# A change to a kernel

A Trainium2 kernel in raw Bass. Each change is traced through the code before it is run; then its result is given, and at the end why.

## The inputs

From the reference program:

~~~python
D_MODEL = 2048
BATCH = 1
SEQ = 256
DEPTH = 1
CHUNK = 64
Q_BLOCK = 128
SB_HEADS = 8
SB_HEAD_DIM = 128
D_SB = SB_HEADS * SB_HEAD_DIM
D_CONV = D_MODEL // 2
CONV_WIDTH = 31
D_FF = 4 * D_MODEL
EPS = 1e-6
IN_SPLITS = (D_SB, D_SB, D_SB, D_CONV, D_CONV, D_MODEL, D_MODEL)
D_IN = sum(IN_SPLITS)
MEM_LEN = 256
RMS_EPS = 1e-6
DN_HEAD_DIM = 128
DN_WIDTH = D_MODEL // 2
DN_HEADS = DN_WIDTH // DN_HEAD_DIM
DN_CONV = 4
DN_CHUNK = 64
RW_HEAD_DIM = 64
RW_WIDTH = D_MODEL - DN_WIDTH
RW_HEADS = RW_WIDTH // RW_HEAD_DIM
RW_DECAY_LORA = 64
RW_AAA_LORA = 64
RW_GATE_LORA = 128
RW_GN_EPS = 64e-5
DN_COLS = 4 * DN_WIDTH + 2 * DN_HEADS
RW_COLS = 3 * RW_WIDTH + RW_DECAY_LORA + RW_AAA_LORA + RW_GATE_LORA
IN_COLS = DN_COLS + RW_COLS
XA_HEADS = 4
XA_HEAD_DIM = 128
XA_WIDTH = XA_HEADS * XA_HEAD_DIM
FFN_HIDDEN = 4 * D_MODEL
_drawn_inputs = setup_inputs
def setup_inputs(seed=0):
    out = dict(first_inputs(seed))
    for name, value in second_inputs(seed + 1).items():
        if name != "x":
            out[name + "_2"] = value
    return out
def setup_inputs(seed=0):
    import zlib
    import numpy as np
    out = dict(_drawn_inputs(seed))
    spreads = {}
    factors = {'g_conv_ln': 3.865,
     'b_conv_ln': 4.654,
     'g_post_mix': 3.362,
     'g_pre_mlp': 3.772,
     'g_post_mlp': 4.06,
     'mix_norm_w_2': 4.854,
     'dn_norm_w_2': 64.0,
     'rw_w2_2': 64.0,
     'rw_a0_2': 5.393,
     'rw_a2_2': 5.964,
     'rw_k_k_2': 64.0,
     'rw_k_a_2': 8.0,
     'rw_ln_w_2': 175.908,
     'rw_ln_b_2': 200.0,
     'xa_norm_w_2': 42.911,
     'mem_norm_w_2': 43.053,
     'ffn_norm_w_2': 35.328,
     'final_norm_w_2': 21.082}
    for name, (base, spread) in spreads.items():
        noise = np.random.default_rng([zlib.crc32(name.encode()), seed]).standard_normal(out[name].shape)
        drawn = base * np.exp(spread * noise) if base else spread * noise
        out[name] = jnp.asarray(drawn.astype(out[name].dtype))
    for name, factor in factors.items():
        out[name] = (out[name] * factor).astype(out[name].dtype)
    return out
~~~

## The kernel

This version passes the check below. Parts that the changes do not touch are left out, as marked.

~~~python
from contextlib import ExitStack
import numpy as np
import concourse.bass as bass
from concourse import mybir
F32 = mybir.dt.float32
F32R = mybir.dt.float32r
ALU = mybir.AluOpType
ACT = mybir.ActivationFunctionType
AX = mybir.AxisListType
P = 128
T = 256
D = 2048
DT = D // P
EPS = 1e-6
PAD = 4
COLS = T + PAD
# ... lines 17 to 40 left out
HALF = P // 2
DN_H, RW_H, RW_D = 8, 16, 64
RW_DECAY = float(np.exp(-0.5))
XA_H, XA_D = 4, 128
def constants():
    i = np.arange(P)
    later = (i[:, None] >= i[None, :]).astype(np.float32)
    before = (i[:, None] < i[None, :]).astype(np.float32)
    big = np.where(before > 0, 0.0, -1e30).astype(np.float32)
    incl = (i[:, None] <= i[None, :]).astype(np.float32)
# ... lines 51 to 62 left out
class Gemm:
# ... lines 64 to 66 left out
        self.tokens = kind in ("tokens", "tokens add")
# ... lines 68 to 83 left out
    def before(self, t):
# ... lines 85 to 93 left out
    def done(self, ins, name, r=0):
        self.n += 1
        assert self.at(name, r) == self.n, (name, r, self.names[(self.n - 1) % len(self.names)])
        ins.then_inc(self.sem, 1)
    def wait(self, eng, name, r=0):
        eng.wait_ge(self.sem, self.at(name, r))
# ... lines 100 to 103 left out
def build_program(nc, a, out):
    plan = Plan()
    ctx = ExitStack()
    with ctx:
        base = 16640
        top = [base]
        def at(name, shape, dt, offset=None):
            size = 4 * int(np.prod(shape[1:]))
            if offset is None:
                offset = top[0]
                top[0] += (size + 31) // 32 * 32
            return nc.alloc_sbuf_tensor_at(name, shape, dt, offset=offset)
        def sem(name):
            return ctx.enter_context(nc.semaphore(name))
# ... lines 118 to 120 left out
        half = at("half", [P, 2, T], F32)
# ... lines 122 to 126 left out
        xa = at("xa", [P, DT, 2 * T], F32R)
        xb_at = top[0]
        xb = at("xb", [P, DT, 2 * T], F32R)
        work_at = top[0]
        work = at("work", [P, 64, COLS], F32)
# ... lines 132 to 139 left out
        def const(name):
            return cst[:, CONSTS.index(name), :]
        def v1(name, i=0):
            return vec[:, V1[name] + i:V1[name] + i + 1]
        pg = ctx.enter_context(nc.psum_tensor("pg", [P, 2, 2, 2 * T], F32))
        p4 = ctx.enter_context(nc.psum_tensor("p4", [P, 4, 512], F32))
# ... lines 146 to 195 left out
        def dve_link(ins):
            seq["dve"] += 1
            ins.then_inc(dve_seq, 1)
            nc.vector.wait_ge(dve_seq, seq["dve"])
# ... lines 200 to 203 left out
        def run_blocks(eng, n, unroll, body, after=None, each=None):
# ... lines 205 to 220 left out
        def load_weights(sp, g, part=0):
# ... lines 222 to 234 left out
            def block(i, v):
                first = sp.snap(g.n0 + (i * g.unroll + v) * g.bw) if not isinstance(i, int) else g.n0 + (i * g.unroll + v) * g.bw
                for j in range(g.groups):
# ... lines 238 to 240 left out
                    sp.dma_start(wide(raw[:, slot]) if g.tokens else raw[:, slot],
                                 w[:, k:k + g.kg, bass.ds(first, g.bw)]).then_inc(raw_in[slot], 16)
            run_blocks(sp, g.blocks, g.unroll, block)
        def split_hi_one(act, g, j):
# ... lines 245 to 247 left out
            nc.scalar.activation(hi[:, slot], raw[:, slot], ACT.Copy).then_inc(hi_ready, 1)
# ... lines 249 to 252 left out
        def split_hi(act, g, i, v, each=None, left=0):
            for j in range(g.groups - left):
# ... lines 255 to 257 left out
                nc.scalar.activation(hi[:, slot, :, 0:g.tiles * P], raw[:, slot, :, 0:g.tiles * P], ACT.Copy).then_inc(hi_ready, 1)
                if each:
                    each()
        def take_half(act, g, i, v):
# ... lines 262 to 267 left out
            if g.bias is None:
                nc.scalar.activation(half[:, 0:g.tiles, :], pg[:, par, 0:g.tiles, T:2 * T], ACT.Copy).then_inc(half_out, 1)
# ... lines 270 to 275 left out
        def gemm_act(act, g, after=None, follows=None, each=None, left=0, after_first=False):
# ... lines 277 to 297 left out
        def evacuate(dve, g, i, v):
# ... lines 299 to 324 left out
            dve.wait_ge(half_out, g.h0 + g.before(t) + 1)
            if g.kind == "store":
                nc.vector.tensor_tensor(place, psum, half[:, :, :], ALU.add).then_inc(evacuated, 1)
                return
            own = g.sum0 + g.before(t) + 1
            if g.kind in ("add", "mult"):
                nc.vector.tensor_tensor(half[:, :, :], psum, half[:, :, :], ALU.add).then_inc(summed, 1)
# ... lines 332 to 335 left out
            if g.kind == "scaled":
                nc.vector.tensor_tensor(half[:, :, :], psum, half[:, :, :], ALU.add).then_inc(summed, 1)
# ... lines 338 to 351 left out
            nc.vector.tensor_tensor(sq[:, :, :], psum, half[:, :, :], ALU.add).then_inc(summed, 1)
# ... lines 353 to 364 left out
        def gemm_dve(dve, g, after=None, follows=None, each=None, left=0, ahead=None):
# ... lines 366 to 395 left out
        def gemm_pe(pe, g, after=None, x_tiles=None, of=None, each=None, begun=0):
# ... lines 397 to 451 left out
        def first_act(act, j):
            act.wait_ge(resid_in[j], 16)
            for k in range(4 * j, 4 * j + 4):
                nc.scalar.activation(xb[:, k, 0:T], resid[:, k], ACT.Copy, scale=v1("g_pre_mix", k)).then_inc(first_hi, 1)
# ... lines 456 to 465 left out
        def square_tile(act, n, k, src, off, tile0):
            if n or k >= 2:
                act.wait_ge(norm_used, DT * n + k - 1)
            nc.scalar.activation(sq[:, k % 2], src[:, tile0 + k, off:off + T], ACT.Square).then_inc(norm_sq, 1)
        def norm_act(act, n, src, off, tile0, ready, k0=0):
# ... lines 471 to 534 left out
        def norm_total(pe, n):
            pe.wait_ge(norm_used, DT * (n + 1))
            nc.tensor.matmul(ps[0][:, 0:T], lhsT=const("ones"), rhs=sq_sum[:, :], start=True, stop=True).then_inc(norm_sum, 1)
# ... lines 538 to 542 left out
        def token_squares(m, tokens=range(2)):
# ... lines 544 to 604 left out
        def resid_turn_act(act):
            for q in range(4):
                act.wait_ge(acc_turned, 4 + q + 1)
                nc.scalar.activation(acc[:, :, 2 * q:2 * q + 2, PAD:COLS],
                                     turned_bank(q).rearrange("p t (n c) -> p t n c", n=2), ACT.Copy).then_inc(acc_added, 1)
# ... lines 610 to 619 left out
        def norm_split_act(act, m, x, tmp=half, k0=0, k1=DT):
            for k in range(k0, k1):
                act.wait_ge(norm_nx, DT * m + k + 1)
                nc.scalar.activation(x[:, k, 0:T], tmp[:, k % 2], ACT.Copy).then_inc(norm_hi, 1)
        def gained_act(act, n, m, gain, k):
            nc.scalar.activation(xa[:, k, 0:T], resid[:, k], ACT.Copy, scale=gain(k)).then_inc(norm_hi, 1)
# ... lines 626 to 671 left out
        def norm_split_dve(dve, m, x, src, off, tile0, gain, x_tiles, tmp=half, k0=0, k1=DT):
# ... lines 673 to 689 left out
        def y_weight_act(act, k, weight):
            y = work[:, YS + k, PAD:COLS]
            nc.scalar.activation(y, y, ACT.Copy, scale=weight(k)).then_inc(y_weighted, 1)
# ... lines 693 to 711 left out
        def y_scale_dve(dve, e, q, n):
# ... lines 713 to 715 left out
            nc.vector.tensor_tensor(y4(q), y4(q), root[:, None, :].to_broadcast([P, 4, T]), ALU.mult).then_inc(y_ready, 1)
# ... lines 717 to 727 left out
        def next_act(act, e, n, q, weight):
            if not e:
                wait_added(act, e, q)
            for k in range(4 * q, 4 * q + 4):
                if e:
                    act.wait_ge(acc_tile, k + 1)
                nc.scalar.activation(xa[:, k, 0:T], resid[:, k], ACT.Copy, scale=weight(k)).then_inc(norm_hi, 1)
# ... lines 735 to 780 left out
        def att_pe(pe, m):
# ... lines 782 to 792 left out
            if m % 2 == 0:
# ... lines 794 to 803 left out
                nc.tensor.transpose(ps[2][:, P:T], v[:, P:T], const("ident")).then_inc(att_vp, 1)
# ... lines 805 to 810 left out
        def att_act(act, m):
            h = m // 2
            if m % 2 == 0 and h > 0:
                act.wait_ge(att_o, h)
                nc.scalar.activation(xb[:, h - 1, 0:T], ps[3][:, 0:T], ACT.Copy).then_inc(att_hi, 1)
            if h >= SB_H:
                return
            if m % 2 == 0:
# ... lines 819 to 821 left out
                nc.scalar.activation(vt[:, :, :], ps[2][:, 0:T].rearrange("p (a b) -> p a b", a=2),
                                     ACT.Copy).then_inc(att_vt, 1)
# ... lines 824 to 830 left out
        def att_dve(dve, m):
# ... lines 832 to 838 left out
            if m % 2 == 0:
# ... lines 840 to 846 left out
                nc.vector.tensor_tensor(diag(la), diag(la), both("before"), ALU.mult).then_inc(att_sp, 1)
# ... lines 848 to 869 left out
        def ln_act(act, m):
# ... lines 871 to 883 left out
            if m == 5:
                act.wait_ge(ln_f, 1)
                nc.scalar.activation(xb[:, 8:16, 0:T], conv_y, ACT.Copy).then_inc(ln_hi, 1)
# ... lines 887 to 914 left out
        def merge_act(act, m):
            if m >= 0:
                act.wait_ge(merged, m + 1)
                nc.scalar.activation(pair(xa, m), pair(gates(TGS), m), ACT.Copy).then_inc(merged_hi, 1)
        def merge_dve(dve, m):
            if m >= 1:
                dve.wait_ge(merged_hi, m)
                nc.vector.tensor_tensor(pair(xa, m - 1, T, 2 * T), pair(gates(TGS), m - 1),
                                        pair(xa, m - 1).bitcast(F32), ALU.subtract).then_inc(x_ready, 2)
# ... lines 924 to 935 left out
        DQ, DK, DV, DZ, RR, RK, RV, RL, RG, GA, GB = 0, 8, 16, 24, 32, 40, 48, 56, 57, 58, 59
# ... lines 937 to 948 left out
        for p in range(FF_PIECES):
            ff2 += [Gemm(plan, f"w1_{p}", a["ffn_w1_2"], D, p * D, D, xa, "relu2", (xb, 0, 0), norm=6),
                    Gemm(plan, f"w2_{p}", a["ffn_w2_2"], D, 0, D, xb, "tokens add", (acc, 0, PAD), k0=p * D)]
        def over(name, shape, region, byte):
            start = {"xa": xa_at, "xb": xb_at, "work": work_at}[region]
            return at(name, shape, F32, start + byte)
        masks = over("masks", [P, LEVELS, HALF], "work", 60 * COLS * 4)
# ... lines 956 to 958 left out
        dn_xx = over("dn_xx", [P, 2, 2, 4, HALF], "xb", 4096 * 2)
        dn_xt = slot("dn_xt", 3)
        dn_nm, dn_tt = (over(f"dn_{x}", [P, 8, HALF], "xb", 4096 * n) for n, x in ((4, "nm"), (5, "tt")))
# ... lines 962 to 973 left out
        rw_c = over("rw_c", [P, 16, P + 1], "work", 8 * COLS * 4)
        rw_ep = over("rw_ep", [P, 16, P + 1], "work", 0)
        rw_em = over("rw_em", [P, 16, P + 1], "work", 16 * COLS * 4)
        rw_d = over("rw_d", [P, 8, T], "work", 24 * COLS * 4)
        rw_bn = rw_d
        rw_kf = over("rw_kf", [P, 8, T], "work", 0)
        rw_vt = over("rw_vt", [P, 8, 2, P], "work", 8 * COLS * 4)
        rw_bt = over("rw_bt", [P, 8, P], "work", 16 * COLS * 4)
        rw_kt = over("rw_kt", [P, 8, P], "work", 16 * COLS * 4 + 4096)
        rw_tt = over("rw_tt", [P, 8, HALF], "work", GA * COLS * 4)
        rw_bt2 = over("rw_bt2", [P, 4, P], "work", 0)
        rw_kt2 = over("rw_kt2", [P, 4, P], "work", 2048)
        rw_cut = over("rw_cut", [P, 2, HALF], "work", 4096)
        rw_sf = over("rw_sf", [P, 2, RW_D], "work", 6656)
        rw_kk = over("rw_kk", [P, 8, T], "xb", 16384)
        rw_a = over("rw_a", [P, 8, T], "xb", 16384 + 8192)
        rw_lw = [over("rw_lw0", [P, 512], "xb", 18432), over("rw_lw1", [P, 512], "xb", 22528)]
        rw_nm = [over(f"rw_nm{c}", [P, 8, HALF], "xa", 2048 * c) for c in range(2)]
        rw_rh = over("rw_rh", [P, 2, RW_D], "xa", 4096)
        rw_sa = [over(f"rw_sa{q}", [P, 2, RW_D], "xa", 4608 + 512 * q) for q in range(4)]
        rw_sa_odd = over("rw_sa_odd", [P, 2, RW_D], "work", 7168)
        sa_of = lambda r, q: rw_sa_odd if r % 2 and not q else rw_sa[q]
        rw_s = [over(f"rw_s{q}", [P, 2, RW_D], "xa", 6656 + 512 * q) for q in range(3)]
        rw_xx = [over(f"rw_xx{c}", [P, 2, 2, 4, HALF], "xa", byte) for c, byte in enumerate((8192, 12288, 28672))]
# ... lines 998 to 1004 stand in the diff
        xv = over("xv", [P, 4, 2, P], "work", 16 * COLS * 4 + 16384)
        inv_pe = [x + s_ for l in range(LEVELS) for x in ([f"t{l}", f"u{l}"] if l else ["t0"]) for s_ in "ab"]
        inv_dve = ["m0a", "m0b", "m1a", "u0a", "m1b", "u0b"]
# ... lines 1008 to 1011 left out
        LOW, HIGH = slice(0, HALF), slice(HALF, P)
        half4 = lambda n: ps[n][:, 0:T].rearrange("p (b c) -> p b c", b=4)
        upper4 = lambda n: ps[2 * n][:, T:2 * T].rearrange("p (b c) -> p b c", b=4)
        update = lambda n: p4[:, 2 * n:2 * n + 2, T:T + P].rearrange("p x (b c) -> p x b c", b=4)
# ... lines 1016 to 1019 left out
        def both_alternate(xx, n, l):
            run = 1 << l
            whole = xx[:, n]
            return bass.AP(tensor=whole.tensor, offset=whole.offset,
# ... lines 1024 to 1115 left out
        class Trio:
            def __init__(self, name, pe, dve, act, pool=None):
                self.pool = Steps(sem(f"{name}_pool"), pool) if pool else None
                self.pe, self.dve, self.act = (Steps(sem(f"{name}_{e}"), x) for e, x in
                                               (("pe", pe), ("dve", dve), ("act", act)))
# ... lines 1121 to 1212 left out
            L2.dve.done(nc.vector.tensor_tensor(k, k, l2_rn[:, 1:8:2], ALU.mult), "done", b)
# ... lines 1214 to 1233 left out
        def gates_dve(dve):
            blocks_out(dve, g_gab)
            dve.wait_ge(masks_in, 32)
            GT.act.wait(dve, "beta")
# ... lines 1238 to 1257 left out
        def gates_pe(pe):
            yield from skip(5)
            GT.dve.wait(pe, "g")
            GT.act.wait(pe, "beta")
# ... lines 1262 to 1269 left out
            GT.pe.done(nc.tensor.matmul(ps[3][:, 0:16], lhsT=const("incl"), rhs=gt[:, 0:16], start=True, stop=True), "gc")
# ... lines 1271 to 1285 left out
        def dn_pe(pe, r):
            H = 4 * r
# ... lines 1288 to 1354 left out
        def dn_act(act, r):
            H = 4 * r
# ... lines 1357 to 1366 left out
            for n, (hh, c) in enumerate(units):
                beta = gt[:, 16 + 8 * c + H + hh:16 + 8 * c + H + hh + 1]
# ... lines 1369 to 1387 left out
        def dn_dve(dve, r):
            H = 4 * r
# ... lines 1390 to 1479 left out
        rw_r, rw_k, rw_v = (work[:, t:t + 8, PAD:COLS] for t in (RR, RK, RV))
        RP = Trio("rwp", ["wa0", "wa1", "kk", "bonus", "bt", "vt01", "vt23", "b2"],
                  ["scan0", "scan1", "sc", "k", "kk", "ba", "alpha", "beta", "bonus", "kappa", "rho", "bn", "bn3"],
# ... lines 1483 to 1487 left out
        ctok = lambda x, a_: x[:, :, a_:a_ + P].rearrange("p (j c) t -> p j c t", c=2)
        jc = lambda x: x.rearrange("p j (c t) -> p j c t", c=2)
        pg8 = pg[:, :, :, :].rearrange("p a b (c t) -> p (a b c) t", c=2)
        pgq = lambda n: pg[:, n].rearrange("p a (b c) -> p (a b) c", b=4)
        def shift_dve(dve, g, first, shifted, m):
            dve.wait_ge(evacuated, g.b0 + m + 3)
            t0 = first + 2 * m
            dve_link(nc.vector.tensor_tensor(shift_d[:, :, :], work[:, t0:t0 + 2, PAD - 1:COLS - 1],
                                             work[:, t0:t0 + 2, PAD:COLS], ALU.subtract))
            for j in range(2):
                x = work[:, t0 + j, PAD:COLS]
                ins = nc.vector.scalar_tensor_tensor(out=x, in0=shift_d[:, j], scalar=v2("rw_mu_2", t0 - RR + j), in1=x,
                                                     op0=ALU.mult, op1=ALU.add)
            ins.then_inc(shifted, 1)
            dve.wait_ge(shifted, m + 1)
        def lora_act(act):
            act.wait_ge(l_shifted, 1)
            nc.scalar.activation(work[0:64, RL, PAD:COLS], work[0:64, RL, PAD:COLS], ACT.Tanh)
            RP.act.done(nc.scalar.activation(work[:, RG, PAD:COLS], work[:, RG, PAD:COLS], ACT.Sigmoid), "tanh")
        vt_of = lambda m, n: rw_vt[:, 2 * m:2 * (m + n)].rearrange("p j c t -> p (j c) t")
        def rw_turn_pe(out, x, odd):
            if not odd:
                return nc.tensor.transpose(out, x, const("ident"))
            for p, h in enumerate((LOW, HIGH)):
                ins = nc.tensor.matmul(out[h], lhsT=x[:, (HIGH, LOW)[p]], rhs=const("ident"), start=True, stop=True)
            return ins
# ... lines 1514 to 1518 left out
        def rwp_pe(pe):
# ... lines 1520 to 1522 left out
            for h in range(2):
                if h:
                    RP.act.wait(pe, "wa0")
                for j in range(4):
                    for n, half_ in enumerate((slice(0, 64), slice(64, P))):
# ... lines 1528 to 1535 left out
            yield from skip(13)
            RP.act.wait(pe, "max")
            RP.dve.wait(pe, "bonus")
            RP.pe.done(eight("ones_head", rw_d), "bonus")
            yield from skip(2)
            RP.act.wait(pe, "bonus")
            RP.dve.wait(pe, "kappa")
            for n, src in enumerate((rw_a, rw_k)):
                for j in range(8):
                    ins = rw_turn_pe(p4[:, 2 * n + j // 4, (j % 4) * P:(j % 4 + 1) * P], src[:, j, 0:P], j % 2)
            RP.pe.done(ins, "bt")
            yield
            RP.act.wait(pe, "kt")
            mat(pe, "ba", 0)
            yield
        def rwp_act(act):
            def gates_in(h):
                RP.pe.wait(act, f"wa{h}")
                for j in range(4):
# ... lines 1555 to 1557 left out
                    ins = nc.scalar.activation(rw_a[:, i], all4[:, 4 + j], ACT.Sigmoid, bias=v2("rw_a0_2", i))
# ... lines 1559 to 1567 left out
            for j in range(8):
                ins = nc.scalar.activation(rw_kk[:, j], rw_k[:, j], ACT.Copy, scale=v2("rw_k_k_2", j))
# ... lines 1570 to 1572 left out
            RP.act.done(nc.scalar.activation(rw_d[:, :, :], rw_kk[:, :, :], ACT.Square), "sq")
# ... lines 1574 to 1599 left out
            RP.act.done(nc.scalar.activation(rw_kt[:, :, :], quad(2), ACT.Copy), "kt")
            ba_act(act, 0)
            yield
        def rwp_dve(dve):
            def scan(h):
                RP.act.wait(dve, f"wa{h}")
                for c in range(8 * h, 8 * h + 8):
                    ins = nc.vector.tensor_tensor_scan(rw_c[:, c, 1:P + 1], const("ones"), rw_c[:, c, 1:P + 1], 0.0, ALU.mult,
# ... lines 1608 to 1617 left out
            dve_link(nc.vector.tensor_copy(rw_mid, rw_c[:, :, 64]))
            RP.dve.done(nc.vector.tensor_tensor(rw_c[:, :, :], rw_c[:, :, :], rw_mid[:, :, None].to_broadcast([P, 16, P + 1]),
# ... lines 1620 to 1622 left out
            RP.dve.done(nc.vector.tensor_tensor(rw_k, rw_k, rw_kf[:, :, :], ALU.mult), "k")
            yield from skip(4)
            RP.act.wait(dve, "root")
            RP.dve.done(nc.vector.tensor_tensor(rw_kk[:, :, :], rw_kk[:, :, :], rw_d[:, :, :], ALU.mult), "kk")
            yield
            RP.dve.wait(dve, "kk")
            RP.dve.done(nc.vector.tensor_tensor(rw_a[:, :, :], rw_a[:, :, :], rw_kk[:, :, :], ALU.mult), "ba")
            yield
            RP.act.wait(dve, "ep")
            RP.dve.wait(dve, "ba")
            RP.dve.done(nc.vector.tensor_tensor(jc(rw_kk[:, :, :]), jc(rw_kk[:, :, :]), ctok(rw_ep, 0), ALU.mult), "alpha")
            yield
            RP.dve.done(nc.vector.tensor_tensor(jc(rw_a[:, :, :]), jc(rw_a[:, :, :]), ctok(rw_em, 1), ALU.mult), "beta")
            yield
            dve.wait_ge(r_shifted, 4)
            RP.dve.wait(dve, "k")
            for j in range(8):
                ins = nc.vector.scalar_tensor_tensor(out=rw_d[:, j], in0=rw_r[:, j], scalar=v2("rw_r_k_2", j), in1=rw_k[:, j],
                                                     op0=ALU.mult, op1=ALU.mult)
            RP.dve.done(ins, "bonus")
            yield
            dve_link(nc.vector.tensor_tensor(fac, rw_ep[:, 0:16:2, P], rw_em[:, 1:16:2, 0], ALU.mult))
            RP.dve.wait(dve, "bonus")
            RP.dve.done(nc.vector.tensor_tensor(jc(rw_k), jc(rw_k), ctok(rw_em, 1), ALU.mult), "kappa")
            yield
            RP.dve.done(nc.vector.tensor_tensor(jc(rw_r), jc(rw_r), ctok(rw_ep, 1), ALU.mult), "rho")
            yield from skip(6)
# ... lines 1650 to 1667 stand in the diff
        halves = (LOW, HIGH)
        by_half = [(2 * p + o, c) for p in range(2) for c in range(2) for o in range(2)]
        unit = lambda hh, c: 4 * (hh % 2) + 2 * (hh // 2) + c
        place = lambda r, hh: (2 * r + hh // 2, halves[hh % 2])
# ... lines 1672 to 1679 stand in the diff
        r_psum = lambda q: pg[:, 0, :, T:T + RW_D] if q else r0_psum
        y_psum = lambda p: p4[:, 2 * p + 1, 0:T].rearrange("p (j c t) -> p j c t", j=2, c=2)
        rw_update = lambda n: p4[:, 2 * n, T:T + P].rearrange("p (b c) -> p b c", b=4)
        def rw_inverse_pe(pe, r):
            x = rw_xx[r % 3]
            for l in range(1, TOP):
                for s_, (n, four) in FOUR.items():
# ... lines 1687 to 1693 left out
                    for m in range(4):
                        for h in halves:
# ... lines 1696 to 1699 left out
                for s_, (n, four) in FOUR.items():
# ... lines 1701 to 1703 left out
                    for m in range(4):
                        for h in halves:
# ... lines 1706 to 1713 left out
        def rw_inverse_act(act, r):
            for l in range(1, TOP):
                for s_, (n, four) in FOUR.items():
# ... lines 1717 to 1719 left out
                    RW.act.done(nc.scalar.activation(rw_tt[:, four], half4(2 * n), ACT.Copy), f"t{l}{s_}", r)
# ... lines 1721 to 1739 left out
        def rw_start_dve(dve, r):
            RB.act.wait(dve, "ba", r)
            RX.done(nc.vector.tensor_tensor(rw_xx[r % 3][:, :, 1], mat_of(rw_ba[r % 2]),
                                            masks[:, 0, None, None, :].to_broadcast([P, 2, 4, HALF]), ALU.mult), "cut", r)
        def rw_turned_dve(dve, r):
            x = rw_xx[r % 3]
            RX.wait(dve, "cut", r)
            RX.done(nc.vector.tensor_tensor(x[:, :, 1], masks[:, LEVELS - 1, None, None, :].to_broadcast([P, 2, 4, HALF]),
                                            x[:, :, 1], ALU.subtract), "eye", r)
# ... lines 1749 to 1763 stand in the diff
            j, hb = place(r, hh)
            return h, rw_vt[h, j, q // 2, hb]
        def from_values_pe(r, q):
            for hh in range(4):
                h, v = values(r, q, hh)
                ins = nc.tensor.matmul(r_psum(q)[h, hh % 2], lhsT=rw_ka[r % 2][h, unit(hh, q // 2)], rhs=v,
                                       start=True, stop=(not q))
            RT.pe.done(ins, f"k{q}" if q else "r0", r)
        def sa_pe(r, q):
            for hh in range(4):
                h = halves[part_of(hh, q)]
                ins = nc.tensor.matmul(sa_psum[h, hh % 2], lhsT=rw_xx[r % 3][h, hh % 2, 1, 2 * (hh // 2) + q // 2],
                                       rhs=rw_rh[h, hh % 2], start=True, stop=True)
            RT.pe.done(ins, f"sa{q}", r)
        def state_pe(r, q):
            for hh in range(4):
                h, v = values(r, q, hh)
                j, hb = place(r, hh)
                out = s_psum[hb, hh // 2]
                b, k = ((x[h, j // 2, hb] for x in (rw_bt2, rw_kt2)) if q == 2 else (x[h, j, hb] for x in (rw_bt, rw_kt)))
                nc.tensor.matmul(out, lhsT=b, rhs=sa_of(r, q)[h, hh % 2], start=True, stop=False)
                ins = nc.tensor.matmul(out, lhsT=k, rhs=v, start=False, stop=True)
            RT.pe.done(ins, f"s{q + 1}", r)
        def from_state_pe(pe, r, q):
            RT.pe.wait(pe, f"k{q}", r)
            for hh in range(4):
                j, hb = place(r, hh)
                ins = nc.tensor.matmul(r_psum(q)[halves[part_of(hh, q)], hh % 2], lhsT=rw_kk[hb, j, tokens(q)],
                                       rhs=rw_s[q - 1][hb, hh // 2], start=False, stop=True)
            RT.pe.done(ins, f"r{q}", r)
        def y_of(hh, q):
            return y_psum(part_of(hh, q))[halves[hh % 2], hh // 2, q // 2]
        def y_values_pe(r):
            for q in range(4):
                for hh in range(4):
                    h, v = values(r, q, hh)
                    ins = nc.tensor.matmul(y_of(hh, q), lhsT=v, rhs=rw_kr[r % 2][h, unit(hh, q // 2)], start=(not q), stop=False)
            RT.pe.done(ins, "v", r)
        def y_state_pe(pe, r):
            RT.pe.wait(pe, "v", r)
            for q in range(1, 4):
                for hh in range(4):
                    j, hb = place(r, hh)
                    ins = nc.tensor.matmul(y_of(hh, q), lhsT=rw_s[q - 1][hb, hh // 2], rhs=RHO[hb, j, tokens(q)],
                                           start=False, stop=False)
            RT.pe.done(ins, "rho", r)
# ... lines 1810 to 1820 stand in the diff
            RW.dve.wait(pe, f"u{TOP - 1}b", r)
            RT.act.wait(pe, "r0", r)
# ... lines 1823 to 1834 stand in the diff
            from_state_pe(pe, r, 1)
            yield
            RT.act.wait(pe, "r1", r)
            sa_pe(r, 1)
            if r < 2:
                mat(pe, "ba", r + 2)
            yield
# ... lines 1842 to 1848 stand in the diff
            from_state_pe(pe, r, 2)
            if r:
                RY.act.wait(pe, "y", r - 1)
            y_values_pe(r)
            yield
            RT.act.wait(pe, "r2", r)
            sa_pe(r, 2)
            if r < 3:
                mat(pe, "ka", r + 1)
            yield
# ... lines 1859 to 1865 stand in the diff
            from_state_pe(pe, r, 3)
            yield
            RT.act.wait(pe, "r3", r)
# ... lines 1869 to 1875 stand in the diff
            blocks_out(pe, g_rv)
            turn_v_pe(pe, 0, pg[:, 1, 0])
            RP.pe.done(turn_v_pe(pe, 1, pg[:, 1, 1]), "vt01")
            yield from skip(3)
            RP.act.wait(pe, "vt01")
            turn_v_pe(pe, 2, pg[:, 1, 0])
            RP.pe.done(turn_v_pe(pe, 3, pg[:, 1, 1]), "vt23")
            mat(pe, "ba", 1)
            yield from skip(3)
            RP.act.wait(pe, "vt23")
            for n, src in enumerate((rw_a, rw_k)):
                for j in range(8):
# ... lines 1888 to 1898 stand in the diff
        def rw_pe(pe, r):
            if not r:
                RP.dve.wait(pe, "rho")
# ... lines 1902 to 1906 left out
                y_sa_pe(pe, r)
        def ba_act(act, r):
            RB.pe.wait(act, "ba", r)
# ... lines 1910 to 1916 stand in the diff
            for p in range(2):
                out = bass.AP(tensor=tile.tensor, offset=tile.offset + p * HALF,
                              ap=[tile.ap[0], [COLS + HALF * (1 - 2 * p), 2], [P, 2], [1, HALF]])
                ins = nc.scalar.activation(out, y_psum(p), ACT.Copy)
            RY.act.done(ins, "y", r)
        def tail_act(act, r):
            def rh(q):
                RT.pe.wait(act, f"r{q}", r)
                RT.act.done(nc.scalar.activation(rw_rh[:, :, :], r_psum(q), ACT.Copy, scale=-1.0), f"r{q}", r)
            def sa(q):
                RT.pe.wait(act, f"sa{q}", r)
                RT.act.done(nc.scalar.activation(sa_of(r, q)[:, :, :], sa_psum, ACT.Copy), f"sa{q}", r)
# ... lines 1929 to 1934 left out
            RT.pe.wait(act, "s1", r)
            RT.act.done(nc.scalar.activation(rw_s[0][:, :, :], s_psum, ACT.Copy), "s1", r)
            yield
            rh(1)
            RT.act.wait(act, "s1", r)
            for j in range(2):
                ins = nc.scalar.activation(rw_sf[:, j], rw_s[0][:, j], ACT.Copy, scale=fac[:, 2 * r + j:2 * r + j + 1])
            RT.act.done(ins, "s1f", r)
# ... lines 1943 to 1955 left out
        def rw_act(act, r, tails):
            for i, _ in enumerate(rw_inverse_act(act, r)):
                if r:
                    next(tails[r - 1])
                elif i in (1, 4):
                    name = "vt01" if i == 1 else "vt23"
                    RP.pe.wait(act, name)
                    RP.act.done(nc.scalar.activation(vt_of(i // 4 * 2, 2), pgq(1), ACT.Copy), name)
                elif i == 7:
                    RP.pe.wait(act, "b2")
                    for n, (name, x) in enumerate((("b2", rw_bt2), ("k2", rw_kt2))):
                        RP.act.done(nc.scalar.activation(x[:, :, :], pg[:, 1, n].rearrange("p (a b) -> p a b", a=4), ACT.Copy),
                                    name)
                if i == 3 and r < 3:
                    ba_act(act, r + 1)
                if i == 9:
                    next(tails[r])
            if r == 3:
# ... lines 1974 to 1986 stand in the diff
                RT.act.wait(dve, "s1f", r)
                for j in range(2):
                    ins = nc.vector.scalar_tensor_tensor(out=rw_s[1][:, j], in0=s_psum[:, j], scalar=fac[:, 2 * r + j:2 * r + j + 1],
                                                         in1=rw_sf[:, j], op0=ALU.mult, op1=ALU.add)
            else:
                RT.dve.wait(dve, "s2", r)
# ... lines 1993 to 2006 stand in the diff
                    RP.dve.done(nc.vector.tensor_tensor(rw_bn[:, 6:8], rw_bn[:, 6:8], rw_v[:, 6:8], ALU.mult), "bn3")
                if i == 4:
# ... lines 2009 to 2029 stand in the diff
                    ins = nc.vector.tensor_scalar(rw_bn[:, j], rw_bn[:, j], v2("rw_ln_b_2", j), None, ALU.add)
                dve_link(ins)
        def rw_pool(pool, r):
            if not r:
                pool.wait_ge(slab_used, last_slab(g_rv) + RING)
            RB.act.wait(pool, "ba", r)
            for l in range(1, TOP):
                for s_, (n, four) in FOUR.items():
# ... lines 2038 to 2041 left out
                    RW.pool.done(nc.gpsimd.tensor_tensor(rw_nm[l % 2][:, four], rw_ba[r % 2][:, four], mask(l),
                                                         ALU.mult), f"m{l}{s_}", r)
        RN = Trio("rwn", ["mean", "var", "gate"], ["mid", "y1", "y3", "y4", "lo"], ["sq", "ln", "root", "hi"])
        def rwn_pe(pe):
            RY.act.wait(pe, "y", 3)
            RN.pe.done(eight("ones_head", rw_r), "mean")
# ... lines 2048 to 2249 left out
        def _(pool):
# ... lines 2251 to 2271 left out
            RY.act.wait(pool, "y", 3)
# ... lines 2273 to 2279 left out
        def _(act):
# ... lines 2281 to 2398 left out
            for h in range(2):
                x = outs[:, 0, 4 * h:4 * h + 4]
                nc.scalar.activation(x, x, ACT.Copy, scale=token_inv[:, 0:1]).then_inc(out_act, 1)
        @block.vector
        def _(dve):
# ... lines 2404 to 2406 left out
            nc.vector.memset(half[:, :, :], 0.0).then_inc(half_zero, 1)
# ... lines 2408 to 2652 left out
~~~

## The check

Each version is built for the chip and then run in the instruction-level simulator with its race detector on. The run must end, and the outputs must be finite and agree with the reference within bounds. A version can fail by a data race, a semaphore race, a deadlock, NaN or inf, wrong values, a read of memory that it has not written, or a refusal by the build. The simulator fills memory that was never written with NaN and refuses most reads of bytes that still belong to an earlier tile.

## Change 1, to the kernel above

~~~diff
--- before.py
+++ after.py
@@ -998,7 +998,9 @@
         rw_ba = [over(f"rw_ba{c}", [P, 8, HALF], "xa", 16384 + 2048 * c) for c in range(2)]
         rw_ka = [sq[:, :, :].rearrange("p a (b c) -> p (a b) c", c=HALF), over("rw_ka", [P, 8, HALF], "xa", 20480)]
         rw_kr = [over(f"rw_kr{c}", [P, 8, HALF], "xa", 22528 + 2048 * c) for c in range(2)]
-        rw_br = [over("rw_br0", [P, 8, HALF], "work", 4608), over("rw_br1", [P, 8, HALF], "xa", 26624)]
+        rw_br = [over("rw_br0", [P, 8, HALF], "work", 4608), over("rw_br1", [P, 8, HALF], "xa", 26624),
+                 half[:, :, :].rearrange("p a (b c) -> p (a b) c", c=HALF)]
+        rw_wide = over("rw_wide", [P, 4096 + 40 * COLS], "xb", 16384)
         rw_g2 = over("rw_g2", [P, 1024], "xa", 20480)
         xs = over("xs", [P, 8, T], "work", 16 * COLS * 4)
         xp = over("xp", [P, 8, T], "work", 16 * COLS * 4 + 8192)
@@ -1650,18 +1652,23 @@
             RP.act.wait(dve, "bonus")
             dve.wait_ge(v_shifted, 3)
             RP.dve.done(nc.vector.tensor_tensor(rw_bn[:, 0:6], rw_bn[:, 0:6], rw_v[:, 0:6], ALU.mult), "bn")
+            for n, name in enumerate(("before", "incl")):
+                for h in halves:
+                    ins = nc.vector.tensor_copy(rw_cut[h, n], const(name)[h, h])
+            dve_link(ins)
             rw_start_dve(dve, 0)
+            br_dve(dve, 0)
             rw_turned_dve(dve, 0)
             yield
         TOP = LEVELS - 1
         RHO = work[:, RR:RR + 8, PAD:COLS]
-        MATS = {"ba": (rw_a, rw_kk), "ka": (rw_k, rw_kk), "kr": (rw_k, RHO), "br": (rw_a, RHO)}
+        MATS = {"ba": rw_a, "ka": rw_k}
         RW = Trio("rw", [f"{x}{l}{s_}" for l in range(1, TOP) for x in "tu" for s_ in "ab"],
                   [f"{x}{l}{s_}" for l in range(1, TOP) for x in ("uv" if l + 1 < TOP else "u") for s_ in "ab"],
                   [f"t{l}{s_}" for l in range(1, TOP) for s_ in "ab"], [f"m{l}{s_}" for l in range(1, TOP) for s_ in "ab"])
         RX = Steps(sem("rw_x0"), ["cut", "eye", "x0"])
-        RB = Trio("rw_ba", ["ba"], ["none"], ["ba"])
-        RM = Trio("rw_mats", ["ka", "kr", "br"], ["ka", "kr", "br"], ["none"])
+        RB = Trio("rw_ba", ["ba"], ["br"], ["ba"])
+        RM = Trio("rw_mats", ["ka"], ["ka", "kr"], ["none"])
         RT = Trio("rw_tail", ["r0", "sa0", "s1", "k1", "r1", "sa1", "s2", "k2", "r2", "v", "sa2", "s3", "k3", "r3", "sa3", "rho"],
                   ["s2", "s3"], ["r0", "sa0", "s1", "r1", "s1f", "sa1", "r2", "sa2", "r3", "sa3"])
         RY = Trio("rw_y", ["y"], ["none"], ["y"])
@@ -1672,8 +1679,8 @@
         part_of = lambda hh, q: (q % 2) ^ (hh // 2)
         tokens = lambda q: slice(q * HALF, (q + 1) * HALF)
         mat_of = lambda x: x[:, :, :].rearrange("p (n m) c -> p n m c", n=2)
-        mat_psum = pg[:, 0, :, 0:T].rearrange("p n (m c) -> p n m c", m=4)
-        ba0_psum = p4[:, 2:4, 0:T].rearrange("p n (m c) -> p n m c", m=4)
+        score_psum = lambda r, name, k: (p4[:, 2:4] if name == "ba" and not r else pg[:, 0]).rearrange(
+            "p n (m x c) -> p n m x c", m=4, x=2)[:, :, :, k]
         sa_psum = pg[:, 1, 0, 0:P].rearrange("p (n c) -> p n c", n=2)
         r0_psum = pg[:, 1, 1, 0:P].rearrange("p (n c) -> p n c", n=2)
         s_psum = pg[:, 1, :, T:T + RW_D]
@@ -1749,15 +1756,21 @@
             RX.wait(dve, "eye", r)
             RX.done(nc.vector.transpose(x[:, :, 0].rearrange("p n b c -> p n (b c)"), x[:, :, 1].rearrange("p n b c -> p n (b c)")),
                     "x0", r)
+        def alpha_rho(hb, j, q):
+            alpha = rw_wide[hb, j * T + q * HALF:j * T + (q + 1) * HALF]
+            rho = 4096 + (RR + j) * COLS + PAD + q * HALF
+            return bass.AP(tensor=alpha.tensor, offset=alpha.offset,
+                           ap=[alpha.ap[0], [rho - j * T - q * HALF, 2], [1, HALF]])
         def mat(pe, name, r):
-            left, right = MATS[name]
-            bank = mat_psum if r or name != "ba" else ba0_psum
+            left = MATS[name]
+            bank = p4[:, 2:4] if name == "ba" and not r else pg[:, 0]
             for hh, c in by_half:
                 j, hb = place(r, hh)
+                m = 2 * (hh // 2) + c
                 for p, h in enumerate(halves):
-                    t = tokens(2 * c + (p ^ (hh // 2)))
-                    ins = nc.tensor.matmul(bank[h, hh % 2, 2 * (hh // 2) + c], lhsT=left[hb, j, t], rhs=right[hb, j, t],
-                                           start=True, stop=True)
+                    q = 2 * c + (p ^ (hh // 2))
+                    ins = nc.tensor.matmul(bank[h, hh % 2, m * P:(m + 1) * P].rearrange("p (x c) -> p x c", x=2),
+                                           lhsT=left[hb, j, tokens(q)], rhs=alpha_rho(hb, j, q), start=True, stop=True)
             (RB if name == "ba" else RM).pe.done(ins, name, r)
         def values(r, q, hh):
             h = halves[part_of(hh, q)]
@@ -1810,11 +1823,11 @@
         def y_sa_pe(pe, r):
             RT.act.wait(pe, "sa3", r)
             RT.pe.wait(pe, "rho", r)
-            RM.dve.wait(pe, "br", r)
+            RB.dve.wait(pe, "br", r)
             for q in range(4):
                 for hh in range(4):
                     h = halves[part_of(hh, q)]
-                    ins = nc.tensor.matmul(y_of(hh, q), lhsT=sa_of(r, q)[h, hh % 2], rhs=rw_br[r % 2][h, unit(hh, q // 2)],
+                    ins = nc.tensor.matmul(y_of(hh, q), lhsT=sa_of(r, q)[h, hh % 2], rhs=rw_br[r % 3][h, unit(hh, q // 2)],
                                            start=False, stop=(q == 3))
             RY.pe.done(ins, "y", r)
         def tail_pe(pe, r):
@@ -1823,12 +1836,9 @@
             sa_pe(r, 0)
             if r:
                 y_sa_pe(pe, r - 1)
-            RM.dve.wait(pe, "kr", r)
-            mat(pe, "br", r)
             yield
             RT.act.wait(pe, "sa0", r)
             state_pe(r, 0)
-            RM.dve.wait(pe, "br", r)
             from_values_pe(r, 1)
             yield
             RT.act.wait(pe, "s1", r)
@@ -1842,7 +1852,7 @@
             RT.act.wait(pe, "sa1", r)
             state_pe(r, 1)
             if r < 2:
-                RB.act.wait(pe, "ba", r + 2)
+                RB.dve.wait(pe, "br", r + 2)
             from_values_pe(r, 2)
             yield
             RT.dve.wait(pe, "s2", r)
@@ -1859,7 +1869,7 @@
             RT.act.wait(pe, "sa2", r)
             state_pe(r, 2)
             if r < 3:
-                RM.dve.wait(pe, "ka", r + 1)
+                RM.dve.wait(pe, "kr", r + 1)
             from_values_pe(r, 3)
             yield
             RT.dve.wait(pe, "s3", r)
@@ -1869,7 +1879,6 @@
             sa_pe(r, 3)
             y_state_pe(pe, r)
             if r < 3:
-                mat(pe, "kr", r + 1)
                 from_values_pe(r + 1, 0)
             yield
         def beside_first_pe(pe):
@@ -1888,11 +1897,10 @@
                     ins = nc.tensor.matmul(pg[halves[j % 2], 1, n, (j // 2) * P:(j // 2 + 1) * P],
                                            lhsT=src[:, j, tokens(2)], rhs=const("ident"), start=True, stop=True)
             RP.pe.done(ins, "b2")
-            RB.act.wait(pe, "ba", 1)
+            RB.dve.wait(pe, "br", 1)
             mat(pe, "ka", 0)
             yield from skip(3)
             RM.dve.wait(pe, "ka", 0)
-            mat(pe, "kr", 0)
             RP.act.wait(pe, "k2")
             from_values_pe(0, 0)
             yield
@@ -1910,7 +1918,7 @@
             if r >= 2:
                 RW.pool.wait(act, f"m{TOP - 1}b", r - 2)
                 RX.wait(act, "cut", r - 2)
-            RB.act.done(nc.scalar.activation(mat_of(rw_ba[r % 2]), mat_psum if r else ba0_psum, ACT.Copy), "ba", r)
+            RB.act.done(nc.scalar.activation(mat_of(rw_ba[r % 2]), score_psum(r, "ba", 0), ACT.Copy), "ba", r)
         def y_out_act(act, r):
             RY.pe.wait(act, "y", r)
             tile = work[:, RR + 2 * r, PAD:COLS]
@@ -1974,13 +1982,15 @@
                 rest_of(tails[r])
                 y_out_act(act, r)
         def mat_dve(dve, name, to, cut, r):
-            RM.pe.wait(dve, name, r)
-            RM.dve.done(nc.vector.tensor_tensor(mat_of(to), mat_psum, rw_cut[:, cut, None, None, :].to_broadcast([P, 2, 4, HALF]),
-                                                ALU.mult), name, r)
+            RM.pe.wait(dve, "ka", r)
+            RM.dve.done(nc.vector.tensor_tensor(mat_of(to), score_psum(r, "ka", cut),
+                                                rw_cut[:, cut, None, None, :].to_broadcast([P, 2, 4, HALF]), ALU.mult), name, r)
         def br_dve(dve, r):
-            if r >= 2:
-                RY.pe.wait(dve, "y", r - 2)
-            mat_dve(dve, "br", rw_br[r % 2], 1, r)
+            if r == 3:
+                RY.pe.wait(dve, "y", 0)
+            RB.act.wait(dve, "ba", r)
+            RB.dve.done(nc.vector.tensor_tensor(mat_of(rw_br[r % 3]), score_psum(r, "ba", 1),
+                                                rw_cut[:, 1, None, None, :].to_broadcast([P, 2, 4, HALF]), ALU.mult), "br", r)
         def state_dve(dve, r, q):
             RT.pe.wait(dve, f"s{q + 1}", r)
             if q == 1:
@@ -1993,14 +2003,7 @@
                 ins = nc.vector.tensor_tensor(rw_s[2][:, :, :], s_psum, rw_s[1][:, :, :], ALU.add)
             RT.dve.done(ins, f"s{q + 1}", r)
         def rw_dve(dve, r):
-            if not r:
-                for n, name in enumerate(("before", "incl")):
-                    for h in halves:
-                        ins = nc.vector.tensor_copy(rw_cut[h, n], const(name)[h, h])
-                dve_link(ins)
             for i, _ in enumerate(rw_inverse_dve(dve, r)):
-                if i == 0 and r:
-                    br_dve(dve, r - 1)
                 if i == 1 and not r:
                     shift_dve(dve, g_rv, RV, v_shifted, 3)
                 if i == 3 and not r:
@@ -2009,21 +2012,20 @@
                     if r:
                         state_dve(dve, r - 1, 1)
                     if r < 3:
+                        br_dve(dve, r + 1)
                         rw_start_dve(dve, r + 1)
                 if i == 6:
                     if r >= 2:
                         RT.pe.wait(dve, "k3", r - 2)
                     mat_dve(dve, "ka", rw_ka[r % 2], 0, r)
+                    if r >= 2:
+                        RT.pe.wait(dve, "v", r - 2)
+                    mat_dve(dve, "kr", rw_kr[r % 2], 1, r)
                 if i == 7 and r:
                     state_dve(dve, r - 1, 2)
                 if i == 8 and r < 3:
                     rw_turned_dve(dve, r + 1)
-                if i == 9:
-                    if r >= 2:
-                        RT.pe.wait(dve, "v", r - 2)
-                    mat_dve(dve, "kr", rw_kr[r % 2], 1, r)
             if r == 3:
-                br_dve(dve, r)
                 state_dve(dve, r, 1)
                 state_dve(dve, r, 2)
                 for j in range(8):
~~~

### Trace

1. Hunks in order.
- 998: third `rw_br` buffer, a view of `half`; `rw_wide` from xb+16384 reaching into `work`.
- 1650: `rw_cut` copies move into `rwp_dve`; `br_dve(dve, 0)` added; RB.dve gets "br", RM.pe keeps only "ka".
- 1672: `score_psum` slices of whole banks `p4[:, 2:4]` or `pg[:, 0]`.
- 1749: `alpha_rho`; `mat` writes 128 columns per unit, filling both banks.
- 1810: `y_sa_pe` waits on RB.dve "br", reads `rw_br[r % 3]`.
- 1823: `mat(pe, "br")` and waits RM.dve "kr", "br" removed.
- 1842, 1859: waits become RB.dve "br" r+2 and RM.dve "kr" r+1.
- 1869, 1888: `mat(pe, "kr")` removed; wait becomes RB.dve "br" 1.
- 1910: `ba_act` reads slice 0.
- 1974, 1993, 2009: `mat_dve`, `br_dve` rewritten; "kr" moves to i==6, `br_dve(r + 1)` to i==4.

2. Is `alpha_rho` addressed correctly? xb holds 16·512·4 = 32768 bytes and `work_at` follows it. `rw_wide` element 4096 is therefore work byte 0, and element 0 is `rw_kk`. For j=3, q=2, alpha starts at 896 and rho = 4096+35·260+4+128 = 13328, so the step is 12432. For j=0 the step is 12420, for j=7 12448. All are below 32768, which the Trainium skill (SBUF) gives as the step that fails. The last element, 4096+39·260+4+255 = 14495, lies inside the row of 14496. Every later dim stays in its partition, so x=0 is alpha and x=1 is RHO.

3. Output layout. `bank[h, hh % 2, m*128:(m+1)*128]` split x=2 matches `(m x c)` in `score_psum`, and `mat_of` gives n=hh%2, m, as `unit` does. Each matmul is a closed group of 128 fp32 columns, inside one bank. "br" uses cut 1 on the "ba" scores, "ka" cut 0 and "kr" cut 1 on the "ka" scores, the same four products as the old MATS.

4. `rw_cut` now written earlier. It is work bytes 4096 to 4608, inside `rw_ep` (0 to 8256) and `rw_kf`; `rw_br0` (4608 to 6656) likewise. The DVE reads `rw_ep` last in "rho". Later it waits RP.act "bonus", behind RP.pe "bonus", behind RP.act "max" and RP.dve "bonus", which followed `RP.dve.wait(dve, "k")`. `RP.act.wait(dve, "ep")` covers the ScalarE write. Is the read in "rho" finished before the copies? Both are on the DVE queue, and the copies stand behind `dve.wait_ge(v_shifted, 3)`, which likely covers it. `dve_link(ins)` then orders the copies before `br_dve(0)`.

5. `mat ba 0` now reads RHO. It is issued in `rwp_pe` after `RP.dve.wait(pe, "kappa")` and `RP.act.wait(pe, "kt")`. RHO is rewritten in place by the step after kappa: `tensor_tensor(jc(rw_r), jc(rw_r), ctok(rw_ep, 1))`, "rho". The printed `RP.dve.wait(pe, "rho")` stands in `rw_pe`, after `rwp_pe`. Before the change RHO was first read by `mat kr 0`, behind that wait. Does anything order "rho" before `mat ba 0`? The chain: "kt" needs PE "bt", which needs ACT "bonus" and DVE "kappa"; ACT "bonus" follows PE "bonus", which needs DVE "bonus" (count 9). In the DVE list kappa is 10 and rho is 11. No printed wait on this chain reaches 11. The `rwp_act` lines 1574 to 1599 are left out, as are 1528 to 1535.

6. A hint in the printed layout bears on those lines. `rw_kt` sits at work 16·COLS·4+4096, inside `rw_em`, last read by "kappa"; `rw_ep`, read by "rho", is at work 0. ScalarE's writes of `rw_bt`, `rw_kt` need only kappa, which "bt" carries. `rw_bn` is `rw_d`, written by ACT "bonus" after PE "bonus" read it; "rho" touches neither. So no printed buffer gives ScalarE a reason to wait for rho before "kt". On the printed lines, a PE read of work tiles 32 and 33 is unordered with the DVE write "rho". In time the write likely ends before 16 turns plus two copies do, so values may be right, but no printed wait links them.

7. p4 banks for round 0. `mat ba 0` now overwrites all of p4[2:4], after "kt" read `quad(2)`. `br_dve(0)` reads them after `RB.act.wait(dve, "ba", 0)`, so ScalarE and DVE do not share a bank. The next PE writers are the inverse (`half4(2n)`, `rw_update` in p4 banks 0 and 2) and `y_psum` in banks 1, 3. `br_dve(0)` precedes `rw_turned_dve(0)` on the DVE queue, whose "x0" feeds the inverse; the inverse's waits are left out.

8. pg[:, 0] with whole banks. `r_psum(q)` at columns 256 to 320 is now overwritten by `mat`. In the tail of r=0: `RT.act.wait "r1"` precedes `mat ba 2`; `from_values_pe(0, 2)` follows the wait on "br" 2, which follows ACT "ba" 2. `mat ka 1` follows ACT "r2", and `from_values_pe(0, 3)` follows "kr" 1, counted after "ka" 1. `from_values_pe(r, 1)` lost its wait: the last DVE reader is "kr" r. For r≥1, "kr" r was waited in tail r−1. For r=0, tail 0 waits `RW.dve u{TOP-1}b`, issued after i==6 on DVE if the inverse ends past that index, as i==8 and i==9 indicate. ACT "r3" of r−1 was waited before `sa_pe(r−1, 3)`. `mat ba 1` follows `blocks_out(pe, g_rv)`, and `mat ka 0` follows "br" 1. This step holds.

9. Semaphore counts. RB.dve "br": r=0 in `rwp_dve`, then 1, 2, 3 at i==4 of rounds 0, 1, 2, giving counts 1 to 4. RM.dve alternates ka, kr: 1,2 up to 7,8. Could "br" r+2 deadlock? It needs ACT "ba" r+2 at i==3 of round r+1, the dependency the old wait had, and DVE passes `state_dve(r, 1)` first. That needs PE "s2" of tail r, issued by `state_pe(r, 1)` before the wait on "br" r+2, so it is reachable. `br_dve(3)` waits y0, issued in tail 1 step 0, before round 2's i==4.

10. `rw_br` slots. r=0,1,2 use slots 0,1,2; r=3 reuses slot 0 behind `RY.pe.wait(dve, "y", 0)`. Slot 2 is `half`, 512 floats, the right size; g_rv's evacuation finished earlier on the DVE, and later users are left out. `rw_br1` at xa 26624 is written at round 0, i==4, after RB.act "ba" 1; `rw_ka` at 20480 and `rw_kr` end at 26624, with no overlap. `rw_kr` reuse keeps its wait on "v" r−2, which tail r−2 issues.

11. Weighing. Addresses, layout and counts hold. The one open fault on the printed lines is step 5: `mat(pe, "ba", 0)` reads RHO through `rw_wide` with only kappa and "kt" behind it, while "rho" writes it. It comes first in program order and is missing its link on every schedule, unless the omitted lines order it. The forecast is a data race in SBUF.

Verdict before the run: it fails with a data race (chance of passing: 27 in 100).

### Result

The version read memory that it had not written, or went out of bounds.

~~~text
RuntimeError: Attempt to read data for sbuf tensor rw_wide_122 (id: 79) accessed memory that's potentially conflicting with
  - work_59 (line 115, 
~~~

## Why change 1 failed

Another version passed the same check. Against the failing version (the hunks that bear on the fault; 9 others are left out):

~~~diff
--- before.py
+++ after.py
@@ -1000,7 +1000,8 @@
         rw_kr = [over(f"rw_kr{c}", [P, 8, HALF], "xa", 22528 + 2048 * c) for c in range(2)]
         rw_br = [over("rw_br0", [P, 8, HALF], "work", 4608), over("rw_br1", [P, 8, HALF], "xa", 26624),
                  half[:, :, :].rearrange("p a (b c) -> p (a b) c", c=HALF)]
-        rw_wide = over("rw_wide", [P, 4096 + 40 * COLS], "xb", 16384)
+        rw_ar = over("rw_ar", [P, 2, 8, T], "xb", 16384)
+        rw_beta = over("rw_beta", [P, 8, T], "work", 8 * COLS * 4)
         rw_g2 = over("rw_g2", [P, 1024], "xa", 20480)
         xs = over("xs", [P, 8, T], "work", 16 * COLS * 4)
         xp = over("xp", [P, 8, T], "work", 16 * COLS * 4 + 8192)
@@ -1632,9 +1633,9 @@
             yield
             RP.act.wait(dve, "ep")
             RP.dve.wait(dve, "ba")
-            RP.dve.done(nc.vector.tensor_tensor(jc(rw_kk[:, :, :]), jc(rw_kk[:, :, :]), ctok(rw_ep, 0), ALU.mult), "alpha")
-            yield
-            RP.dve.done(nc.vector.tensor_tensor(jc(rw_a[:, :, :]), jc(rw_a[:, :, :]), ctok(rw_em, 1), ALU.mult), "beta")
+            RP.dve.done(nc.vector.tensor_tensor(jc(rw_ar[:, 0]), jc(rw_kk[:, :, :]), ctok(rw_ep, 0), ALU.mult), "alpha")
+            yield
+            RP.dve.done(nc.vector.tensor_tensor(jc(rw_beta[:, :, :]), jc(rw_a[:, :, :]), ctok(rw_em, 1), ALU.mult), "beta")
             yield
             dve.wait_ge(r_shifted, 4)
             RP.dve.wait(dve, "k")
@@ -1647,7 +1648,7 @@
             RP.dve.wait(dve, "bonus")
             RP.dve.done(nc.vector.tensor_tensor(jc(rw_k), jc(rw_k), ctok(rw_em, 1), ALU.mult), "kappa")
             yield
-            RP.dve.done(nc.vector.tensor_tensor(jc(rw_r), jc(rw_r), ctok(rw_ep, 1), ALU.mult), "rho")
+            RP.dve.done(nc.vector.tensor_tensor(jc(rw_ar[:, 1]), jc(rw_r), ctok(rw_ep, 1), ALU.mult), "rho")
             yield from skip(6)
             RP.act.wait(dve, "bonus")
             dve.wait_ge(v_shifted, 3)
@@ -1757,10 +1758,7 @@
             RX.done(nc.vector.transpose(x[:, :, 0].rearrange("p n b c -> p n (b c)"), x[:, :, 1].rearrange("p n b c -> p n (b c)")),
                     "x0", r)
         def alpha_rho(hb, j, q):
-            alpha = rw_wide[hb, j * T + q * HALF:j * T + (q + 1) * HALF]
-            rho = 4096 + (RR + j) * COLS + PAD + q * HALF
-            return bass.AP(tensor=alpha.tensor, offset=alpha.offset,
-                           ap=[alpha.ap[0], [rho - j * T - q * HALF, 2], [1, HALF]])
+            return rw_ar[hb, :, j, tokens(q)]
         def mat(pe, name, r):
             left = MATS[name]
             bank = p4[:, 2:4] if name == "ba" and not r else pg[:, 0]
~~~

`rw_wide = over("rw_wide", [P, 4096 + 40 * COLS], "xb", 16384)` declares a new tensor that no instruction writes; only `alpha_rho` uses it. Its two slices were written under other names: alpha as `rw_kk`, rho as `work` through `rw_r`.

The rule comes from the message and the check's description: most reads of bytes that still belong to another tile are refused. The first reader is likely the first matmul of `mat(pe, "ba", 0)` (j=0, q=0). It reads elements 0 to 63 and 12420 to 12483, the latter in work tile 32, hence `work_59`. The message is cut off, so `rw_kk` may also be listed. The original kernel read these operands under their writers' names.

The repair declares `rw_ar`, writes "alpha" into `rw_ar[:, 0]` and "rho" into `rw_ar[:, 1]`, and returns `rw_ar[hb, :, j, tokens(q)]`. `rw_ar[:, 1]` covers `rw_a`, so "beta" moves to `rw_beta`. `rw_ar` still lies over `rw_kk` and `rw_a`, but the matmul now reads its bytes under the name that last wrote them.

Only the checker objects to the alias: the addresses are right, and the Trainium skill (SBUF) says later dims step along the same partition (not run on a chip).

The printed hunks of the repair add no wait on "rho", but nine hunks are left out, so the pass does not show whether the failing version ordered "rho" before `mat(pe, "ba", 0)`.

The trace in hindsight. Step 2 went wrong. Its arithmetic recounts correctly (steps 12420, 12432, 12448; last element 14495 of 14496), but it closed with "so x=0 is alpha and x=1 is RHO". It assumed that correct addresses make a legal read and never asked who writes those bytes under the name `rw_wide`. In the diff the name appears only in its declaration and in `alpha_rho`, while the writers are `jc(rw_kk[:, :, :])` and `jc(rw_r)`. The check's description states the refusal. Step 5 even noted the read of RHO, and step 11 that it goes "through `rw_wide`".

Steps 5 and 6 count correctly (kappa 10, rho 11), but their race rested on omitted lines, and step 6 argued from the absence of a reason to wait. Step 11's "The one open fault" is false: the alias refusal follows from printed lines on every schedule and should have ranked first. The race is neither confirmed nor excluded: the run stopped at the refused read, and the hunks left out of the repair may change those waits.

To carry over. When a change declares a new SBUF tensor over existing bytes to join two operands in one access pattern, find the instruction that writes those bytes under the new name before its first read. If there is none, the simulator refuses most such reads, however correct the offsets are.
